# A change to a kernel

A Trainium2 kernel in Tile. Each change is traced through the code before it is run; then its result is given, and at the end why.

## The inputs

From the reference program:

~~~python
D_MODEL = 1024
BATCH = 1
SEQ = 512
DEPTH = 1
CHUNK = 64
EPS = 1e-6
POOL_WINDOWS = (2, 4, 8, 16)
POOL_WIDTH = D_MODEL
POOL_GROUP = POOL_WIDTH // len(POOL_WINDOWS)
LRU_WIDTH = D_MODEL
LRU_BLOCKS = 16
LRU_BLOCK = LRU_WIDTH // LRU_BLOCKS
CONV_WIDTH = 4
LRU_C = 8.0
SB_HEADS = 8
SB_HEAD_DIM = 128
SB_WIDTH = SB_HEADS * SB_HEAD_DIM
Q_BLOCK = 128
N_BRANCH = 3
IN_COLS = POOL_WIDTH + LRU_WIDTH + 3 * SB_WIDTH + N_BRANCH * D_MODEL
D_FF = ((8 * D_MODEL + 3 * 256 - 1) // (3 * 256)) * 256
kernel_name = "hybrid_pool_rglru_stickbreak_block"
_drawn_inputs = setup_inputs
def setup_inputs(seed: int = 0) -> dict:
    key = jax.random.key(seed)
    ks = jax.random.split(key, 24)
    f32 = jnp.float32
    nrm = lambda k, shape, s: jax.random.normal(k, shape, f32) * s
    u = jax.random.uniform(ks[13], (DEPTH, LRU_WIDTH), f32, minval=0.9, maxval=0.999)
    p = u ** (1.0 / LRU_C)
    lru_lambda = jnp.log(p) - jnp.log1p(-p)
    return {
        "x": nrm(ks[0], (BATCH, SEQ, D_MODEL), 1.0),
        "norm_mix": 1.0 + nrm(ks[1], (DEPTH, D_MODEL), 0.02),
        "w_in": nrm(ks[2], (DEPTH, D_MODEL, IN_COLS), D_MODEL ** -0.5),
        "b_gate": nrm(ks[3], (DEPTH, N_BRANCH * D_MODEL), 0.01),
        "w_pool": nrm(ks[4], (DEPTH, len(POOL_WINDOWS), POOL_GROUP, POOL_GROUP), POOL_GROUP ** -0.5),
        "pool_scale": 1.0 + nrm(ks[5], (DEPTH, POOL_WIDTH), 0.1),
        "conv_w": nrm(ks[6], (DEPTH, CONV_WIDTH, LRU_WIDTH), CONV_WIDTH ** -0.5),
        "conv_b": nrm(ks[7], (DEPTH, LRU_WIDTH), 0.01),
        "w_rg": nrm(ks[8], (DEPTH, LRU_BLOCKS, LRU_BLOCK, LRU_BLOCK), LRU_BLOCK ** -0.5),
        "b_rg": nrm(ks[9], (DEPTH, LRU_WIDTH), 0.01),
        "w_ig": nrm(ks[10], (DEPTH, LRU_BLOCKS, LRU_BLOCK, LRU_BLOCK), LRU_BLOCK ** -0.5),
        "b_ig": nrm(ks[11], (DEPTH, LRU_WIDTH), 0.01),
        "lru_lambda": lru_lambda,
        "q_norm": 1.0 + nrm(ks[14], (DEPTH, SB_HEAD_DIM), 0.02),
        "k_norm": 1.0 + nrm(ks[15], (DEPTH, SB_HEAD_DIM), 0.02),
        "w_branch": nrm(ks[16], (DEPTH, N_BRANCH, D_MODEL, D_MODEL), D_MODEL ** -0.5),
        "w_out": nrm(ks[17], (DEPTH, D_MODEL, D_MODEL), D_MODEL ** -0.5),
        "norm_ffn": 1.0 + nrm(ks[18], (DEPTH, D_MODEL), 0.02),
        "w_ffn_gate": nrm(ks[19], (DEPTH, D_MODEL, D_FF), D_MODEL ** -0.5),
        "w_ffn_up": nrm(ks[20], (DEPTH, D_MODEL, D_FF), D_MODEL ** -0.5),
        "w_ffn_down": nrm(ks[21], (DEPTH, D_FF, D_MODEL), D_FF ** -0.5),
    }
def setup_inputs(seed=0):
    import zlib
    import numpy as np
    out = dict(_drawn_inputs(seed))
    spreads = {}
    factors = {'norm_mix': 3.849,
     'b_gate': 8.0,
     'b_rg': 56.405,
     'b_ig': 48.043,
     'q_norm': 8.0,
     'k_norm': 8.0,
     'norm_ffn': 4.571,
     'conv_b': 6.204}
    for name, (base, spread) in spreads.items():
        noise = np.random.default_rng([zlib.crc32(name.encode()), seed]).standard_normal(out[name].shape)
        drawn = base * np.exp(spread * noise) if base else spread * noise
        out[name] = __import__('jax').numpy.asarray(drawn.astype(out[name].dtype))
    for name, factor in factors.items():
        out[name] = (out[name] * factor).astype(out[name].dtype)
    return out
~~~

## The kernel

This version passes the check below. Parts that the changes do not touch are left out, as marked.

~~~python
from contextlib import ExitStack
import concourse.bass as bass
import concourse.tile as tile
from concourse import mybir
from concourse.masks import make_identity
from concourse._compat import with_exitstack
F32 = mybir.dt.float32
F32R = mybir.dt.float32r
BF16 = mybir.dt.bfloat16
AF = mybir.ActivationFunctionType
ALU = mybir.AluOpType
AX = mybir.AxisListType
PSUM = bass.MemoryType.PSUM
P = 128
# ... lines 15 to 29 left out
H = S // 2
AHEAD = 200
PAD = 41
# ... lines 33 to 39 left out
VEC_SIZES = [
    ("norm_mix", 8), ("b_gate", 24), ("pool_scale", 8), ("conv_w", 32), ("conv_b", 8),
    ("b_rg", 8), ("b_ig", 8), ("lru_lambda", 8), ("q_norm", 1), ("k_norm", 1), ("norm_ffn", 8),
]
VOFF = {}
_o = 0
for _n, _s in VEC_SIZES:
    VOFF[_n] = _o
    _o += _s
NV = _o
# ... lines 50 to 55 left out
def layer_kernel(ctx: ExitStack, tc: tile.TileContext, x, xt, vecs, w_in, w_qkv7, w_gate7, w_pool, w_rg, w_ig,
# ... lines 57 to 60 left out
    cst = ctx.enter_context(tc.tile_pool(name="cst", bufs=1))
# ... lines 62 to 78 left out
    def in_order(ap, b=H):
        w = ap.ndim == 3
        if b == H:
            return ap.rearrange("p w (b a) -> p w a b" if w else "p (b a) -> p a b", b=b)
        return ap.rearrange("p (c b a) -> p c a b", a=2, b=b)
    def two(ap, b=H):
        w = ap.ndim == 3
        if b == H:
            return ap.rearrange("p w (a b) -> p w a b" if w else "p (a b) -> p a b", b=b)
        return ap.rearrange("p (c a b) -> p c a b", a=2, b=b)
# ... lines 89 to 103 left out
    def split_w(raw, shape, n, o=0):
# ... lines 105 to 109 left out
        with tc.high_priority(60):
            act(hi, raw, AF.Copy)
            dve.tensor_tensor(lo, raw, hi.bitcast(F32), ALU.subtract)
# ... lines 113 to 122 left out
    def add_gate(br, c):
        add_chunk256(("gate", br, c), w_in, 5120 + br * 1024 + c * 256)
    def add_branch(br, c):
        add_chunk256(("br", br, c), w_branch[br], c * 256)
    def add_pool(g):
        add_chunk256(("pool", g), w_in, g * 256)
    def add_lru(c):
        add_chunk256(("lru", c), w_in, 1024 + c * 256)
# ... lines 131 to 195 left out
    for br in BRANCHES[:2]:
        for c in range(4):
            add_branch(br, c)
# ... lines 199 to 244 left out
    def mm3(ps, lh, ll, rh, rl, start, stop, skip=False, b=H):
        rh, rl = il(rh, b), il(rl, b)
        nc.tensor.matmul(ps, lh, rh, start=start, stop=False, skip_group_check=skip)
        nc.tensor.matmul(ps, lh, rl, start=False, stop=False, skip_group_check=skip)
        nc.tensor.matmul(ps, ll, rh, start=False, stop=stop, skip_group_check=skip)
    def product(a_, b_, ps, half, first, last, ws=(0, 1)):
        for w in ws:
            o = ps[:, w, half * H:(half + 1) * H]
            for k in range(4):
                for n, (a, b) in enumerate(((0, 0), (0, 1), (1, 0))):
                    nc.tensor.matmul(o, a_[a][:, w, k, :], il2(b_[b][:, k, :]),
                                     start=first and n == k == 0,
                                     stop=last and n == 2 and k == 3, skip_group_check=True)
    vt = cst.tile([P, NV], F32, tag="vt", name="vt")
    def vcol(name, i=0):
        o = VOFF[name] + i
        return vt[:, o:o + 1]
    cst.tile([P, PAD], F32, tag="pad", name="pad")
    warm = cst.tile([P, S], BF16, tag="warm", name="warm")
    dve.memset(warm, 1.0)
    idn = cst.tile([P, P], F32, tag="idn", name="idn")
    make_identity(nc, idn)
    ones = cst.tile([P, P], F32, tag="ones", name="ones")
    nc.gpsimd.memset(ones, 1.0)
    mhalf = cst.tile([P, 32], F32, tag="mhalf", name="mhalf")
    nc.gpsimd.memset(mhalf, -0.5)
    def rsqrt(y, ms, n, sfx, t=None, eng=dve):
        if t is None:
            t = cst.tile([P] + list(n), F32, tag="rsq" + sfx[0], name="rsq" + sfx, bufs=2)
        e = mhalf[:, 0:n[0]] if len(n) == 1 else mhalf[:, 0:8].rearrange("p (a b) -> p a b", a=2)
        nc.gpsimd.tensor_tensor(t, ms, e, ALU.pow)
        eng.tensor_tensor(y, t, t, ALU.mult)
        eng.tensor_tensor(y, y, ms, ALU.mult)
        eng.tensor_scalar(y, y, -0.5, 1.5, ALU.mult, ALU.add)
        eng.tensor_tensor(y, y, t, ALU.mult)
    merged = []
    pairs = []
    bg = []
    abg = []
    def nothing():
        pass
    def tick(n=1):
        for _ in range(n):
            if abg:
                abg.pop(0)()
            for _ in range(1 + (len(bg) > 8 and "many" in state)):
                if bg:
                    bg.pop(0)()
    def half_chunk(pss, key, half, rhs, nticks, lo_last=False):
        wh, wl = weights(*key, half)
        if lo_last:
            for lo in range(2):
                for j in range(2):
                    for k in range(4 * half, 4 * half + 4):
                        for w, r in (((wl, 0),) if lo else ((wh, 0), (wh, 1))):
                            nc.tensor.matmul(pss[j], w[:, k % 4, j * P:(j + 1) * P], il(rhs[k][r]),
                                             start=k == 0 and not lo and r == 0,
                                             stop=k == KT - 1 and bool(lo))
            return
        for j in range(2):
            for kk in range(4):
                k = 4 * half + kk
                cs = slice(j * P, (j + 1) * P)
                mm3(pss[j], wh[:, kk, cs], wl[:, kk, cs], rhs[k][0], rhs[k][1],
                    k == 0, k == KT - 1)
            tick(nticks)
    def chunk_psum(key, pool, pair=False):
        nm = "ps_" + "_".join(map(str, key))
        if pool is None:
            return [pmm.tile([P, S], F32, tag="mm", name=nm + f"_{j}") for j in range(2)]
        t = pool.tile([P, 2, S], F32, tag="mm", name=nm)
        return t if pair else [t[:, j, :] for j in range(2)]
    def chan_chunk(key, rhs, nticks=0, pool=None, pair=False):
        pss = chunk_psum(key, pool, pair)
        for half in range(2):
            half_chunk(pss if type(pss) is list else [pss[:, j, :] for j in range(2)], key, half, rhs,
                       nticks)
        return pss
    def merge(br, c, pss, gts):
        for j in range(2):
            if br == BRANCHES[0]:
                if j == 0:
# ... lines 327 to 337 stand in the diff
    gd = {(br, c): dr.tile([2 * P, S], F32, tag=f"gd{br}{c}", name=f"gd{br}{c}")
          for br in range(2) for c in range(4)}
    gd2 = {(cc, j): dr.tile([P, 2, S], F32, tag=f"gd2{cc}{j}", name=f"gd2{cc}{j}")
           for cc in range(2) for j in range(2)}
    yd = [[dr.tile([P, 4, S], F32R, tag=f"yd{p_}{i}", name=f"yd{p_}{i}") for i in range(2)]
          for p_ in "hl"]
    HH = [hp.tile([P, 4, S], F32R, tag=f"HH{i}", name=f"HH{i}") for i in range(2)]
    HL = [hp.tile([P, 4, S], F32R, tag=f"HL{i}", name=f"HL{i}") for i in range(2)]
    hn = [(HH[k // 4][:, k % 4, :], HL[k // 4][:, k % 4, :]) for k in range(KT)]
    qrs = cst.tile([P, 2, 4, 8], F32, tag="qrs", name="qrs")
    qss = cst.tile([P, 4, 8], F32, tag="qss", name="qss")
    invpos = cst.tile([P, 16], F32, tag="invpos", name="invpos")
# ... lines 350 to 355 stand in the diff
        pb = first.enter_context(tc.tile_pool(name="pb", bufs=4, space=PSUM))
        def w4(shape, name, dt=F32):
            return b4(shape, name, "w", dt)
        def t4(shape, name, dt=F32):
            return b4(shape, name, "t", dt)
        wps = pb.tile([P, 2, S], F32, tag="mm", name="warm_ps")
        for i in range(WARM):
            nc.tensor.matmul(wps[:, 0, :], warm[:, 0:P], warm, start=True, stop=True)
        xp = [w4([2, S], f"xt{n}") for n in range(4)]
        xts = [xp[k // 2][:, k % 2, :] for k in range(KT)]
        hu = []
        def load_xt(k):
            nc.sync.dma_start(xts[k], xt[k * P:(k + 1) * P, :])
        def make_h(k):
            t = t4([2, S], f"hu{k}", F32R)
            hh, hl = t[:, 0, :], t[:, 1, :]
            gcol = vcol("norm_mix", k)
            act(hh, xts[k], AF.Copy, scale=gcol)
            dve.scalar_tensor_tensor(hl, xts[k], gcol, hh.bitcast(F32), ALU.mult, ALU.subtract)
            hu.append((hh, hl))
        hi0, lo0 = (t.rearrange("p (a b) -> p a b", a=2) for t in weight_tiles("whi0", "wlo0"))
        raw0 = wp.tile([P, 2, 512], F32, tag="raw", name="raw0")
        ready["first", 0] = hi0, lo0
        src0 = cols(w_in, 0, 2, 5120, 512)
        nc.sync.dma_start(vt, vecs)
        for k in range(2):
            load_xt(k)
            (nc.sync if k else nc.scalar).dma_start(raw0[:, k, :], src0[:, k, :])
            dve.tensor_copy(hi0[:, k, :], raw0[:, k, :])
            dve.tensor_tensor(lo0[:, k, :], raw0[:, k, :], hi0[:, k, :].bitcast(F32), ALU.subtract)
            make_h(k)
        load_xt(2)
        emit_next()
        make_h(2)
        load_xt(3)
        make_h(3)
        load_xt(4)
        emit_next()
        make_h(4)
        for k in range(5, KT):
            load_xt(k)
            make_h(k)
        for i in range(16):
            nc.gpsimd.memset(invpos[:, i:i + 1], 1.0 / (i + 1))
        rx = cst.tile([P, NS], F32, tag="rx", name="rx")
# ... lines 401 to 406 stand in the diff
                t = w4([2, 512], f"xs{sj}")
                nc.sync.dma_start(t, x[sj * P:(sj + 1) * P, :].rearrange("p (e c) -> p e c", e=2))
                for ej in range(2):
                    act(t[:, ej, :], t[:, ej, :], AF.Square, accum_out=ssq[:, sj, ej:ej + 1])
            dve.tensor_tensor(ms, ssq[:, :, 0], ssq[:, :, 1], ALU.add)
            dve.tensor_scalar(ms, ms, 1.0 / D, EPS, ALU.mult, ALU.add)
            rsqrt(rx, ms, (NS,), "a")
        def rms_broadcast():
            ps = pb.tile([P, 2, S], F32, tag="mm", name="rbps")[:, 0, :]
            dg = b4([2, S], "dg")
            for s in range(NS):
                d = dg[:, 0, s * P:(s + 1) * P]
                dve.tensor_scalar(d, idn, rx[:, s:s + 1], None, ALU.mult)
                nc.tensor.matmul(ps[:, s * P:(s + 1) * P], ones, d, start=True, stop=True)
            dve.tensor_copy(rb, ps)
        hf = []
        BT = {}
        BQ = {(i, j): (HH[i][:, :, j * H:(j + 1) * H], HL[i][:, :, j * H:(j + 1) * H])
              for i in range(2) for j in range(2)}
        BQ["11"], BQ["21"], BQ["22"] = BQ[0, 0], BQ[1, 0], BQ[1, 1]
        def norm_h(n):
            t = xp[n]
            for kk in range(2):
                k = 2 * n + kk
                dve.scalar_tensor_tensor(t[:, kk, :], xts[k], vcol("norm_mix", k), rb,
                                         ALU.mult, ALU.mult)
            hf.append(t)
            i, ks = n // 2, slice(2 * (n % 2), 2 * (n % 2) + 2)
            act(HH[i][:, ks, :], t, AF.Copy)
            dve.tensor_tensor(HL[i][:, ks, :], t, HH[i][:, ks, :].bitcast(F32), ALU.subtract)
        def hblk(i, j):
            return [hf[2 * i + n][:, :, j * H:(j + 1) * H] for n in range(2)]
        def diff_h(nm, a, sign, b):
            BT[nm] = mp.tile([P, 4, H], F32, tag="m", name=f"h{nm}")
            for o, p_, q_ in zip(halves(BT[nm]), a(), b()):
                if sign > 0:
                    dve.tensor_tensor(o, p_, q_, ALU.subtract)
                else:
                    dve.scalar_tensor_tensor(o, p_, -1.0, q_, ALU.mult, ALU.subtract)
        def split_t(nm):
            h, l = t4([4, H], f"h{nm}h", F32R), t4([4, H], f"h{nm}l", F32R)
            act(h, BT[nm], AF.Copy)
            dve.tensor_tensor(l, BT[nm], h.bitcast(F32), ALU.subtract)
            BQ[nm] = h, l
        def prepare_t():
            return [lambda: diff_h("T1", lambda: hblk(0, 0), 1, lambda: hblk(0, 1)),
                    lambda: diff_h("T2", lambda: halves(BT["T1"]), -1, lambda: hblk(1, 1)),
                    lambda: diff_h("T3", lambda: hblk(1, 1), 1, lambda: hblk(0, 1)),
                    lambda: diff_h("T4", lambda: halves(BT["T2"]), -1, lambda: hblk(1, 0)),
                    lambda: split_t("T2"), lambda: split_t("T1"), lambda: split_t("T3"), lambda: split_t("T4")]
        def lru_constants():
            dve.tensor_scalar(qg, vcol("q_norm"), QSCALE, None, ALU.mult)
            lam = vt[:, VOFF["lru_lambda"]:VOFF["lru_lambda"] + 8]
            lt = [cst.tile([P, 8], F32, tag=f"lt{i}", name=f"lt{i}") for i in range(5)]
            nlam, eb, ex, s2, acc = lt
            dve.tensor_scalar(nlam, lam, -1.0, None, ALU.mult)
            dve.tensor_tensor(ex, nlam, lam, ALU.min)
            nc.gpsimd.memset(eb, 2.718281828459045)
            nc.gpsimd.tensor_tensor(ex, eb, ex, ALU.pow)
            dve.tensor_scalar(s2, ex, 2.0, None, ALU.add)
            dve.reciprocal(s2, s2)
            dve.tensor_tensor(ex, ex, s2, ALU.mult)
            dve.tensor_tensor(s2, ex, ex, ALU.mult)
            dve.tensor_scalar(acc, s2, 1.0 / 17, 1.0 / 15, ALU.mult, ALU.add)
            for n in (13, 11, 9, 7, 5, 3, 1):
                dve.tensor_tensor(acc, acc, s2, ALU.mult)
                dve.tensor_scalar(acc, acc, 1.0 / n, None, ALU.add)
# ... lines 474 to 481 stand in the diff
                o = two(gt[:, j, :])
                g = in_order(pss[j])
# ... lines 484 to 490 stand in the diff
        bigx = cst.tile([P, 8], F32, tag="bigx", name="bigx")
        def load_lru_weights():
            raw = wp.tile([P, 8, P], F32, tag="raw", name="rawl")
            for n, src in enumerate((w_rg, w_ig)):
                bd = src.rearrange("(t two) i j -> two i t j", two=2)
                for n2 in range(2):
                    q, o = LH[n2], LH[(n + n2) % 2]
                    nc.sync.dma_start(raw[q, :, o], bd[n2])
            hi, lo = w4([8, P], "lwh", F32R), w4([8, P], "lwl", F32R)
            act(hi, raw, AF.Copy)
            dve.tensor_tensor(lo, raw, hi.bitcast(F32), ALU.subtract)
            lw["h"], lw["l"] = hi, lo
# ... lines 503 to 508 stand in the diff
            with tc.high_priority(EARLY):
                for j in range(2):
                    dve.tensor_scalar(two(xc[:, j, :]), in_order(pair[:, j, :]), vcol("conv_w", 24 + 2 * c + j),
                                      vcol("conv_b", 2 * c + j), ALU.mult, ALU.add)
            st = lru[c] = {"xc": xc}
            def conv():
                for d in range(1, 4):
                    for j in range(2):
                        x_, u_ = two(xc[:, j, :]), in_order(u[:, j, :])
                        for o, i in ((x_[:, :, d:], u_[:, :, 0:H - d]), (x_[:, 1, 0:d], u_[:, 0, H - d:])):
                            dve.scalar_tensor_tensor(o, i, vcol("conv_w", 8 * (3 - d) + 2 * c + j), o,
                                                     ALU.mult, ALU.add)
            def split():
                st["h"], st["l"] = b4([2, S], f"xch{c}", "b", F32R), b4([2, S], f"xcl{c}", "b", F32R)
                dve.tensor_copy(st["h"], xc)
                dve.tensor_tensor(st["l"], xc, st["h"].bitcast(F32), ALU.subtract)
                st["r"], st["i"] = b4([2, S], f"lr{c}"), b4([2, S], f"li{c}")
            def gates(j):
                ct = 2 * c + j
                ps = pb.tile([P, 2, S], F32, tag="mm", name=f"lg{c}{j}")
                for n, (w, x_) in enumerate((("h", "h"), ("h", "l"), ("l", "h"))):
                    for n2 in range(2):
                        q = LH[n2]
                        nc.tensor.matmul(ps[:, n2, :], lw[w][q, ct, :], il(st[x_][q, j, :]),
# ... lines 533 to 546 stand in the diff
            def both():
                gates(0)
                gates(1)
            return lambda: early(conv), lambda: early(split), both, tanh
        def lru_exp(cs):
            for c in cs:
# ... lines 553 to 564 stand in the diff
            if c < 2:
                dve.tensor_scalar(t, t, -1.0, 1.0, ALU.mult, ALU.add)
            else:
                act(t, t, AF.Identity, scale=-1.0, bias=1.0)
        def lru_input(c):
            e, s_ = lru[c]["r"], lru[c]["s"]
            dve.scalar_tensor_tensor(s_, e, 1.0, s_, ALU.add, ALU.mult)
            dve.tensor_tensor(s_, s_, lru[c]["i"], ALU.mult)
        def lru_scan(c):
            t, s_ = lru[c]["t"], lru[c]["s"]
            h = lru[c]["i"]
            for j in range(2):
                dve.tensor_tensor_scan(h[:, j, :], t[:, j, :], s_[:, j, :], 0.0, ALU.mult, ALU.add)
            lru[c] = h
        def lru_store(c):
            y = lru.pop(c)
            h, l = b4([2, S], f"yh{c}", "b", F32R), y.bitcast(F32R)
            act(h, y, AF.Copy)
            dve.tensor_tensor(l, y, h.bitcast(F32), ALU.subtract)
            for d, t in zip(yd, (h, l)):
                nc.gpsimd.dma_start(d[c // 2][:, 2 * (c % 2):2 * (c % 2) + 2, :], t)
        lru = {}
        pss = [chunk_psum(("gate", 0, c), pb) for c in range(2)]
        for k in range(KT):
            if k % 2 == 0:
                wh, wl = weights("first", k // 2)
            for w, x_ in ((wh, 0), (wl, 0), (wh, 1)):
                for n in range(4):
                    nc.tensor.matmul(pss[n // 2][n % 2], w[:, k % 2, n * P:(n + 1) * P], il(hu[k][x_]),
                                     start=k == 0 and w is wh and x_ == 0,
                                     stop=k == KT - 1 and x_ == 1)
            if k == 3:
                input_rms()
        bg.append(rms_broadcast)
        bg.extend([lambda n=n: norm_h(n) for n in range(4)])
        bg[2:2] = [lambda: gate_store(0, 0, pss[0], False)]
        bg[4:4] = [lambda: gate_store(0, 1, pss[1], False)]
        pss.append(chan_chunk(("gate", 0, 2), hu, 2, pb))
        bg.append(lambda: gate_store(0, 2, pss[2], False))
        bg.extend([lru_constants, load_lru_weights])
        pss.append(chan_chunk(("gate", 0, 3), hu, 2, pb))
        gate_store(0, 3, pss[3], False)
        tick(len(bg))
        def gate1(c):
            gate_store(1, c, chan_chunk(("gate", 1, c), hn, 1, pb), True)
        def step(*fs):
            bg.append(lambda: [f() for f in fs])
        def of(f, c):
            return lambda: f(c)
        c0, s0, g0, t0 = lru_chunk(0)
        step(c0), step(s0), step(), step()
        c1, s1, g1, t1 = lru_chunk(1)
        step(c1), step(s1), step(g0), step(t0)
        c2, s2, g2, t2 = lru_chunk(2)
        step(of(lru_exp, (0,))), step(c2), step(s2), step(g1)
        gate1(0)
        step(of(lru_decay, 0), t1), step(of(lru_exp, (1,))), step(g2), step(of(lru_input, 0))
        c3, s3, g3, t3 = lru_chunk(3)
        step(c3), step(s3), step(of(lru_decay, 1), of(lru_scan, 0)), step(t2, of(lru_input, 1))
        gate1(1)
        step(of(lru_scan, 1)), step(g3, of(lru_store, 0)), step(t3, of(lru_store, 1)), step(of(lru_exp, (2, 3)))
        gate1(2)
        for f, c in ((lru_decay, 2), (lru_decay, 3), (lru_input, 2)):
            step(of(f, c))
        bg.extend(prepare_t())
        gate1(3)
        def rows(t, i, j):
            return qd[t, i][j * H:(j + 1) * H, :].rearrange("(a p) c -> p a c", p=P)
        def store(t, i, j, r):
            nc.gpsimd.dma_start(rows(t, i, j), r)
        def post(t, i, j, r):
            if t < 2:
                sq = b4([2, 512], f"sq{t}{i}{j}")
                if t == 0:
                    act(sq, r, AF.Square)
                    dve.tensor_reduce(qss[:, 2 * j:2 * j + 2, 4 * i:4 * i + 4],
                                      sq.rearrange("p a (b d) -> p a b d", d=HD), AX.X, ALU.add)
                    store(t, i, j, r)
                    return
                s_ = cst.tile([P, 8], F32, tag="ssq", name=f"ssq{t}{i}{j}", bufs=2)
# ... lines 645 to 650 left out
        def post2(t, i, j, r, s_):
            y = cst.tile([P, 8], F32, tag="krs", name=f"krs{i}{j}", bufs=2)
# ... lines 653 to 655 left out
            for n in range(8):
                act(v[:, n, :], v[:, n, :], AF.Copy, scale=y[:, n:n + 1])
# ... lines 658 to 678 left out
        for t in VKQ:
            ps = {}
            r = {}
            def snap(key, src):
                r[key] = b4([2, 512], f"r{t}{key[0]}{key[1]}")
                with tc.high_priority(EARLY):
                    act(two(r[key]), in_order(src), AF.Copy, scale=-1.0 if key[0] else 1.0)
            def final(key, src):
                v = two(r[key])
                dve.tensor_tensor(v, v, in_order(src), ALU.subtract if key[0] else ALU.add)
# ... lines 689 to 715 left out
        def gate_done(cc, j, t, ps):
            v = two2(t)
            dve.tensor_tensor(v, v, in_order2(ps), ALU.add)
            for w in range(2):
                act(t[:, w, :], t[:, w, :], AF.Sigmoid, scale=-1.0 if j else 1.0,
                    bias=vcol("b_gate", 16 + 2 * (2 * cc + w) + j))
# ... lines 722 to 759 left out
    def split_hl(src, nm):
# ... lines 761 to 763 left out
        dve.tensor_tensor(l, src, h.bitcast(F32), ALU.subtract)
        return h, l
    with ExitStack() as mix:
# ... lines 767 to 784 left out
        def load_pool_weights(h):
            raw = wp.tile([P, 4, 256], F32, tag="raw", name=f"rawp{h}")
            nc.sync.dma_start(raw, w_pool[2 * h:2 * h + 2].rearrange("g (k p) c -> p (g k) c", p=P))
            for g in range(2):
# ... lines 789 to 791 left out
                dve.tensor_tensor(lo, r, hi.bitcast(F32), ALU.subtract)
                pool_w[2 * h + g] = (hi, lo)
        def evac_u(ps, name):
            u = slot(name)
            act(two(u), in_order(ps), AF.Copy)
            return u
        def pool_mean(g, j, u):
# ... lines 799 to 808 left out
            dve.scalar_tensor_tensor(u, prev, 1.0 / w, u, ALU.mult, ALU.subtract)
            pool_p.setdefault(g, []).append(split_hl(u, f"p{g}{j}"))
        def pool_back(g, j):
# ... lines 812 to 819 left out
            sc = vcol("pool_scale", 2 * g + j)
            act(two(yh), in_order(ps), AF.Copy, scale=sc)
            dve.scalar_tensor_tensor(two(yl), in_order(ps), sc, two(yh).bitcast(F32), ALU.mult, ALU.subtract)
# ... lines 823 to 828 left out
        def pool_chunk(g):
            pss = chan_chunk(("pool", g), hn, 1)
            us = [evac_u(pss[j], f"up{g}{j}") for j in range(2)]
# ... lines 832 to 835 left out
        def gate_load(br, c):
            gts = [slot_ld(f"g{br}{c}{j}") for j in range(2)]
            for j in range(2):
                nc.sync.dma_start(gts[j], gd[br, c][j * P:(j + 1) * P, :])
            return gts
        def branch(br, c, rhs):
            gts = gate_load(br, c)
            if br == 0:
                tick()
            merge(br, c, chan_chunk(("br", br, c), rhs, 1), gts)
        ysb = {}
        def head_tasks(h):
            g, j = divmod(h, 4)
            hd = slice(j * HD, (j + 1) * HD)
            st = {}
            def load():
                for t in range(3):
                    r = slot_ld(f"at{h}{t}", (NS, HD))
                    nc.sync.dma_start(r, qd[t, g][:, hd].rearrange("(b p) c -> p b c", p=P))
                    st["raw", t] = r
            def trans():
                for t, gcol in ((0, qg), (1, vcol("k_norm"))):
                    pt = paux.tile([P, S], F32, tag="aux", name=f"pq{h}{t}")
                    for s in range(NS):
                        nc.tensor.transpose(pt[:, s * P:(s + 1) * P], st["raw", t][:, s, :], idn)
                    a = slot_r(f"qkh{h}{t}")
                    b = slot_r(f"qkl{h}{t}")
                    act(a, pt, AF.Copy, scale=gcol)
                    dve.scalar_tensor_tensor(b, pt, gcol, a.bitcast(F32), ALU.mult, ALU.subtract)
                    st[t] = (a, b)
            def vsplit():
                a = slot_r(f"vh{h}", (NS, HD))
                b = slot_r(f"vl{h}", (NS, HD))
                act(a, st["raw", 2], AF.Copy)
                dve.tensor_tensor(b, st["raw", 2], a.bitcast(F32), ALU.subtract)
                st["v"] = a, b
            def scores(a):
                z = pz.tile([P, S], F32, tag="z", name=f"z{h}_{a}")
                qh, ql = st[0]
                kh, kl = st[1]
# ... lines 876 to 884 left out
                for i in ZORDER[a]:
                    _, c0, n = ZSEG[i]
                    cs = slice(c0, c0 + n)
                    zs = in_order(z[:, cs], 64)
                    act(two(K[:, cs], 64), zs, AF.Sigmoid, scale=qrs[:, 1, i, h:h + 1])
                    act(two(A[:, cs], 64), zs, AF.Sigmoid, scale=qrs[:, 0, i, h:h + 1])
# ... lines 891 to 895 left out
                st["A", a] = A
            def wtrans():
                for n, (c0, blocks) in enumerate(((0, [(i, 0) for i in range(4)]),
# ... lines 899 to 901 left out
                    for m, (i, k) in enumerate(blocks):
                        a, zc, _ = ZSEG[i]
                        zc += k * P
                        nc.tensor.transpose(pt[:, m * P:(m + 1) * P], st["A", a][:, zc:zc + P], idn)
                    w = len(blocks) * P
                    act(wth[n][:, c0:c0 + w], pt[:, 0:w], AF.Copy)
                    dve.tensor_tensor(wtl[n][:, c0:c0 + w], pt[:, 0:w],
                                      wth[n][:, c0:c0 + w].bitcast(F32), ALU.subtract)
            def yout():
                ps = paux.tile([P, S], F32, tag="aux", name=f"py{h}")
                vh, vl = st["v"]
# ... lines 913 to 918 left out
                act(two(ysb[h], 64), in_order(ps, 64), AF.Copy)
# ... lines 920 to 923 left out
        def split_y(nm, n, hi, lo, src):
            act(hi, src, AF.Copy)
            dve.tensor_tensor(lo, src, hi.bitcast(F32), ALU.subtract)
            BH[nm][n] = hi, lo
        def first_half(n):
# ... lines 929 to 936 left out
            dve.tensor_tensor(v, y[:, 0:H], y[:, H:S], ALU.subtract)
            split_y("S1", n, *(t[:, n, :] for t in V["S1"]), v)
        def second_half(n):
# ... lines 940 to 943 left out
            dve.scalar_tensor_tensor(v, v, -1.0, y[:, H:S], ALU.mult, ALU.subtract)
            split_y("S2", n, *(t[:, 1, :] for t in hl), v)
        def third_part(n):
            y, b = ysb[n + 4], ysb[n][:, H:S]
            hl = [slot_ld(f"B34{p_}{n}", (2, H), F32R) for p_ in "hl"]
            dve.tensor_tensor(b, y[:, H:S], b, ALU.subtract)
            split_y("S3", n, *(t[:, 0, :] for t in hl), b)
            split_y("S4", n, *(t[:, 1, :] for t in hl), y[:, H:S])
        def fourth_part(n):
            y, v = ysb[n + 4], V["f", n // 2][:, n % 2, :]
            t = slot_r(f"B22{n}", (2, H))
            dve.scalar_tensor_tensor(v, v, -1.0, y[:, 0:H], ALU.mult, ALU.subtract)
            split_y("22", n, t[:, 0, :], t[:, 1, :], v)
        def queue_attention():
            at = (0, 2, 3, 4, 6, 8, 11, 13)
            todo = {}
            for h in range(8):
                for p, f in zip(at, head_tasks(h)):
                    todo.setdefault(PERIOD * h + p + (p > 0), []).append(f)
            for n in range(4):
                todo.setdefault(BT0 + 2 * n, []).append(lambda n=n: first_half(n))
                todo.setdefault(PERIOD * (n + 4) + 16, []).append(lambda n=n: second_half(n))
            for p in range(max(todo) + 1):
                abg.append(lambda fs=todo.get(p, ()): [f() for f in fs])
        load_pool_weights(0)
        queue_attention()
        for g in POOL:
            pool_chunk(g)
        queue_pool_back(POOL[3])
        ylru = []
        for i in range(2):
            yhl = [hp.tile([P, 4, S], F32R, tag=f"{t}{i}", name=f"y{t}{i}") for t in ("HH", "HL")]
            for k2 in range(2):
                for t, d in zip(yhl, yd):
                    nc.gpsimd.dma_start(t[:, 2 * k2:2 * k2 + 2, :], d[i][:, 2 * k2:2 * k2 + 2, :])
            ylru += [tuple(t[:, k, :] for t in yhl) for k in range(4)]
        for c in range(4):
            branch(1, c, ylru)
        hstack.close()
        cor = ctx.enter_context(tc.tile_pool(name="cor", bufs=8, side="right", reuse_waits="tile"))
        def corner(shape, name, dt=F32):
            return cor.tile([P] + shape, dt, tag="r", name=name)
        for c in range(4):
            branch(0, c, ypool)
            if c == 2:
                for u in range(2):
                    for nm, buf in (("11", BY), ("21", BX)):
                        buf[u] = corner([2, 4, P], f"bw{u}{nm}")
                        nc.sync.dma_start(buf[u], bsrc(u, nm))
                    nc.gpsimd.dma_start(BX[u], bsrc(u, "22"), accum_op=ALU.add)
        tick(max(len(bg), len(abg)))
        del state["many"]
    pmms.close()
    fp = ctx.enter_context(tc.tile_pool(name="fp", bufs=4, space=PSUM, reuse_waits="tile"))
    for n in range(2):
        nc.vector.memset(fp.tile([P, 2, S], F32, tag="mm", name=f"skip{n}")[:, 0, 0:1], 0.0)
    mt = [None] * KT
    with ExitStack() as third:
        ap2 = third.enter_context(tc.tile_pool(name="ap2", bufs=4, reuse_waits="tile"))
        bg.extend([lambda n=n: third_part(n) for n in range(4)] + [lambda n=n: fourth_part(n) for n in range(4)])
        gts = {}
        for u in range(2):
            for i in range(2):
                gts[u, i] = ap2.tile([P, 2, S], F32, tag="g", name=f"g2{u}{i}")
                for j in range(2):
                    nc.sync.dma_start(gts[u, i][:, j, :], gd2[u, j][:, i, :])
        lo, hi = slice(0, H), slice(H, S)
        plan = {"11": ("Y", 1, True, 0, lo), "12": ("X", 0, False, None, None),
                "S1": ("X", 1, True, 1, hi), "S2": ("Y", 1, False, 0, hi),
                "S3": ("Y", 1, False, 1, lo), "S4": ("X", 1, False, None, None),
                "22": ("Y", 0, False, None, None)}
        bank, snaps = {}, {}
        def merge7(u, i, ps):
            t, g, c = snaps[u, i], gts[u, i], 2 * u + i
            m = pairs[c]
            with tc.high_priority(60):
                if (u, i) in gated:
                    t = g
                    dve.tensor_tensor(two2(t), two2(g), in_order2(ps), ALU.mult)
# ... lines 1023 to 1029 stand in the diff
            for j in range(2):
                mt[2 * c + j] = h[:, j, :], l[:, j, :]
# ... lines 1032 to 1038 stand in the diff
            if (u, z) not in bank:
                bank[u, z] = fp.tile([P, 2, S], F32, tag="mm", name=f"ps_b{z}{u}")
            ps = bank[u, z]
            ah = weights("b7", u, nm)
            b = BH[nm]
            for w in range(2):
                o = ps[:, w, half * H:(half + 1) * H]
                for k in range(4):
                    for n, (x_, y_) in enumerate(((0, 0), (0, 1), (1, 0))):
                        nc.tensor.matmul(o, ah[x_][:, w, k, :], il2(b[k][y_]), start=first_ and n == k == 0,
                                         stop=n == 2 and k == 3, skip_group_check=True)
            if sn is not None:
                if (u, sn) not in snaps:
                    snaps[u, sn] = ap2.tile([P, 2, S], F32, tag="t", name=f"bt{u}{sn}")
                with tc.high_priority(EARLY):
                    act(two2(snaps[u, sn][:, :, ts_]), in_order2(ps[:, :, hi]), AF.Copy,
                        scale=-1.0 if sn and (u, sn) in gated else 1.0)
            if nm in ("S2", "S3") and (u, sn) in gated:
                gate7(u, sn)
            tick()
            if nm == "S4":
                merge7(u, 0, ps)
            if nm == "22":
                merge7(u, 1, ps)
    late.close()
    with ExitStack() as ffn:
        gp = ffn.enter_context(tc.tile_pool(name="gp", bufs=GBUFS))
        def g4(shape, name, dt=F32):
            return gp.tile([P] + shape, dt, tag="g", name=name)
        def small(name, bufs=1, tag=None, dt=F32):
            return gp.tile([P, S], dt, tag=tag or name, name=name, bufs=bufs)
        onesr = cst.tile([P, P], F32R, tag="onesr", name="onesr")
        act(onesr, ones, AF.Copy)
        sqsum = small("sqsum")
        rb2 = small("rb2")
        x1p = {}
        x1 = []
        h2 = []
        for c in range(4):
            xr = g4([2, S], f"xr{c}")
            nc.sync.dma_start(xr, xt[2 * c * P:(2 * c + 2) * P, :].rearrange("(j p) t -> p j t", p=P))
            if c == 0:
                psh = [chunk_psum(("out", n), fp) for n in range(2)]
                for half in range(2):
                    for n in range(2):
                        half_chunk(psh[n], ("out", n), half, mt, 0, n == half == 0)
            pss = psh[c] if c < 2 else chan_chunk(("out", c), mt, pool=fp)
            hh = g4([2, S], f"h2h{c}", F32R)
            hl = g4([2, S], f"h2l{c}", F32R)
            for j in range(2):
                k = 2 * c + j
                if c % 2 == 0:
                    x1p[c // 2, j] = mp.tile([P, 2, S], F32, tag="m", name=f"x1{c}{j}")
                t = x1p[c // 2, j][:, c % 2, :]
                dve.tensor_tensor(two(t), in_order(pss[j]), two(xr[:, j, :]), ALU.add)
                x1.append(t)
                gcol = vcol("norm_ffn", k)
                act(hh[:, j, :], t, AF.Copy, scale=gcol)
                dve.scalar_tensor_tensor(hl[:, j, :], t, gcol, hh[:, j, :].bitcast(F32), ALU.mult,
                                         ALU.subtract)
                h2.append((hh[:, j, :], hl[:, j, :]))
                if k == 0:
                    act(sqsum, t, AF.Square)
                else:
                    sq = small(f"sq2{k}", 2, "sq2")
                    act(sq, t, AF.Square)
                    dve.tensor_tensor(sqsum, sqsum, sq, ALU.add)
        def rms2():
            sh = small("sqh", 2, "sq2", F32R)
            sl = small("sql", 2, "sq2", F32R)
            act(sh, sqsum, AF.Copy)
            dve.tensor_tensor(sl, sqsum, sh.bitcast(F32), ALU.subtract)
            ps = fp.tile([P, 2, S], F32, tag="mm", name="ps_rms2")[:, 0, :]
            nc.tensor.matmul(ps, onesr, sh, start=True, stop=False)
            nc.tensor.matmul(ps, onesr, sl, start=False, stop=True)
            ms = small("ms2", 2, "sq2")
            t = small("rst2", 2, "sq2")
            dve.tensor_scalar(ms, ps, 1.0 / D, EPS, ALU.mult, ALU.add)
            tc.keep_in_program_order(nc.scalar.preload_act_table_set("natural_log_exp_and_others"))
            act(t, ms, AF.Ln)
            act(t, t, AF.Exp, scale=-0.5)
# ... lines 1120 to 1125 left out
        def norm2(k):
            for j in range(2):
# ... lines 1128 to 1131 left out
                dve.scalar_tensor_tensor(b[:, k % 4, :], x1[k][:, js], vcol("norm_ffn", k),
                                         rb2[:, js], ALU.mult, ALU.mult)
        def split_b(nm, key, which=0):
            h, l = g4([4, H], f"B{which}{nm}h", F32R), g4([4, H], f"B{which}{nm}l", F32R)
            act(h, BN[key], AF.Copy)
            dve.tensor_tensor(l, BN[key], h.bitcast(F32), ALU.subtract)
            B[which, nm] = h, l
        def diff_b(nm, x, y):
            BN[nm] = corner([4, H], f"hn{nm}")
            dve.tensor_tensor(BN[nm], BN[x], BN[y], ALU.subtract)
# ... lines 1142 to 1154 left out
        SUMS = {"S2": (("S3", "11", "21", ALU.subtract), ("S2", "22", "S3", ALU.subtract)),
                "S1": (("S1", "21", "22", ALU.add),),
                "S4": (("S4", "12", "S2", ALU.subtract),)}
# ... lines 1158 to 1185 left out
        def split_a(src, n):
# ... lines 1187 to 1190 left out
            dve.tensor_tensor(l, src, h.bitcast(F32), ALU.subtract)
# ... lines 1192 to 1196 left out
        def split_d2(nm, kh, i, j):
            pin = tc.keep_in_program_order if nm not in ("11", "12") else lambda i: None
# ... lines 1199 to 1203 left out
            for n, src in enumerate(ablk(i, kh, j)):
                ns = slice(2 * n, 2 * n + 2)
                act(h[:, ns, :], src, AF.Copy)
                pin(dve.tensor_tensor(l[:, ns, :], src, h[:, ns, :].bitcast(F32), ALU.subtract))
# ... lines 1208 to 1241 left out
        for c in range(NDIRECT):
# ... lines 1243 to 1247 left out
            for j in range(2):
                sg = small(f"sg{c}{j}", 2, "sq2")
                dve.tensor_tensor(two(sg), in_order(pg[j]), two(rb2), ALU.mult)
                act(sg, sg, AF.Silu)
                dve.tensor_tensor(two(sg), two(sg), in_order(pu[j]), ALU.mult)
# ... lines 1253 to 1255 left out
        for c in range(NDIRECT, NF // 2):
            if c == NF // 2 - 1:
                ah, al = g4([2, S], "ah", F32R), g4([2, S], "al", F32R)
                act(ah, acts[0], AF.Copy)
                dve.tensor_tensor(al, acts[0], ah.bitcast(F32), ALU.subtract)
# ... lines 1261 to 1303 left out
        def in_place(dst, sign, op, other):
            return [lambda kh=kh: [tc.keep_in_program_order(
# ... lines 1306 to 1312 left out
        LATER = {"11": both("12", 1, 0)[1:] + in_place((0, 0), 1.0, ALU.subtract, (0, 1)) + both("S1", 0, 0),
                 "12": in_place((0, 0), -1.0, ALU.subtract, (1, 1)) + both("S2", 0, 0),
                 "S1": in_place((0, 1), -1.0, ALU.add, (1, 1)) + both("S3", 0, 1),
                 "S2": both("S4", 1, 1) + in_place((0, 0), -1.0, ALU.subtract, (1, 0)),
                 "S3": both("22", 0, 0)}
        for e in range(2):
# ... lines 1319 to 1323 left out
            for j in range(4):
# ... lines 1325 to 1328 left out
                if j % 2:
                    with tc.high_priority(EARLY):
                        for t, d in zip(x1[m - 1:m + 1], pds[m - 1:m + 1]):
                            dve.tensor_tensor(two(t), in_order(d), two(t), ALU.add)
# ... lines 1333 to 1347 left out
        def add(q, i, ts_, z, ss):
            t, ps = two2(x1p[q, i][:, :, ts_]), in_order2(XY[q, z][:, :, ss])
            dve.tensor_tensor(t, t, ps, ALU.subtract if i else ALU.add)
        def piece(nm, q, use, ps, half, first, last, ws=(0, 1)):
# ... lines 1352 to 1360 left out
        for nm in DORDER:
# ... lines 1362 to 1364 left out
            for q in range(2):
                if (nm, q) == ("22", 1):
                    make_d(len(dsets))
                    for w, ps in enumerate((XY[1, "y"], XY[0, "x"])):
# ... lines 1369 to 1372 left out
                        dve.tensor_tensor(t, t, in_order2(ps[:, ws, lo]), ALU.subtract)
# ... lines 1374 to 1426 left out
~~~

## The check

Each version is built for the chip and then run in the instruction-level simulator with its race detector on. The run must end, and the outputs must be finite and agree with the reference within bounds. A version can fail by a data race, a semaphore race, a deadlock, NaN or inf, wrong values, a read of memory that it has not written, or a refusal by the build. The simulator fills memory that was never written with NaN and refuses most reads of bytes that still belong to an earlier tile. Tile gives a tile its slot at its first write; tiles of one tag take their slots in the order in which the code first writes them, while other ready work may be reordered; a deadlock over slots is found when the kernel is built.

## Change 1, to the kernel above

~~~diff
--- before.py
+++ after.py
@@ -327,11 +327,11 @@
                     pair = mp.tile([P, 2, S], F32, tag="m", name=f"m{c}")
                     pairs.append(pair)
                 m = pair[:, j, :]
-                dve.tensor_tensor(two(m), in_order(pss[j]), two(gts[j]), ALU.mult)
+                dve.scalar_tensor_tensor(two(m), two(gts[j]), 1.0, in_order(pss[j]), ALU.add, ALU.mult)
                 merged.append(m)
             else:
                 m = merged[2 * c + j]
-                dve.tensor_tensor(two(gts[j]), in_order(pss[j]), two(gts[j]), ALU.mult)
+                dve.scalar_tensor_tensor(two(gts[j]), two(gts[j]), 1.0, in_order(pss[j]), ALU.add, ALU.mult)
                 dve.tensor_tensor(m, m, gts[j], ALU.add)
     qd = {(t, i): dr.tile([S, 512], F32, tag=f"qd{t}{i}", name=f"qd{t}{i}")
           for t in range(3) for i in range(2)}
@@ -350,6 +350,8 @@
     qg = cst.tile([P, 1], F32, tag="qg", name="qg")
     cpos = cst.tile([P, 8], F32, tag="cpos", name="cpos")
     cneg = cst.tile([P, 8], F32, tag="cneg", name="cneg")
+    bhalf = cst.tile([P, 16], F32, tag="bhalf", name="bhalf")
+    brg = cst.tile([P, 8], F32, tag="brg", name="brg")
     with ExitStack() as first:
         ap0 = first.enter_context(tc.tile_pool(name="ap0", bufs=1))
         pools["ap0"] = ap0
@@ -401,6 +403,7 @@
         rbt = b4([2, S], "rb")
         rb = rbt[:, 0, :]
         def input_rms():
+            dve.tensor_scalar(bhalf, vt[:, VOFF["b_gate"]:VOFF["b_gate"] + 16], 0.5, None, ALU.mult)
             ssq = cst.tile([P, NS, 2], F32, tag="ssqa", name="ssqa")
             ms = cst.tile([P, NS], F32, tag="msa", name="msa")
             for sj in range(NS):
@@ -474,8 +477,9 @@
             dve.tensor_tensor(acc, acc, ex, ALU.mult)
             dve.tensor_scalar(nlam, nlam, 0.0, 0.5, ALU.max, ALU.mult)
             dve.tensor_tensor(acc, acc, nlam, ALU.add)
-            dve.tensor_scalar(cpos, acc, 8.0, None, ALU.mult)
-            dve.tensor_scalar(cneg, acc, -16.0, None, ALU.mult)
+            dve.tensor_scalar(cpos, acc, 4.0, None, ALU.mult)
+            dve.tensor_scalar(cneg, acc, -8.0, None, ALU.mult)
+            dve.tensor_scalar(brg, vt[:, VOFF["b_rg"]:VOFF["b_rg"] + 8], 0.5, None, ALU.mult)
         def gate_store(br, c, pss, scaled):
             gt = b4([2, S], f"gt{br}{c}")
             for j in range(2):
@@ -484,7 +488,7 @@
                 if not scaled:
                     dve.tensor_tensor(o, g, two(rb), ALU.mult)
                     g = o
-                act(o, g, AF.Sigmoid, bias=vcol("b_gate", 8 * br + 2 * c + j))
+                act(o, g, AF.Tanh, scale=0.5, bias=bhalf[:, 8 * br + 2 * c + j:8 * br + 2 * c + j + 1])
             nc.gpsimd.dma_start(gd[br, c].rearrange("(j p) t -> p j t", p=P), gt)
         lw = {}
         LH = (slice(0, 64), slice(64, 128))
@@ -503,6 +507,7 @@
             big = vecs[:, VOFF["b_ig"]:VOFF["b_ig"] + 8]
             for n2 in range(2):
                 nc.sync.dma_start(bigx[LH[1 - n2], :], big[LH[n2], :])
+            dve.tensor_scalar(bigx, bigx, 0.5, None, ALU.mult)
         def lru_chunk(c):
             pair = chan_chunk(("lru", c), hn, 1, pb, True)
             u, xc = pair, b4([2, S], f"xc{c}")
@@ -533,14 +538,15 @@
                                          start=n == 0, stop=n == 2)
                 for n2 in range(2):
                     q, o = LH[n2], LH[1 - n2]
-                    act(two(st["r"][q, j, :]), in_order(ps[q, n2, :]), AF.Sigmoid, bias=vcol("b_rg", ct)[q, :])
-                    act(two(st["i"][q, j, :]), in_order(ps[o, n2, :]), AF.Sigmoid, bias=bigx[o, ct:ct + 1])
+                    act(two(st["r"][q, j, :]), in_order(ps[q, n2, :]), AF.Tanh, scale=0.5, bias=brg[q, ct:ct + 1])
+                    act(two(st["i"][q, j, :]), in_order(ps[o, n2, :]), AF.Tanh, scale=0.5, bias=bigx[o, ct:ct + 1])
             def tanh():
                 st["t"] = b4([2, S], f"lt{c}")
-                dve.tensor_tensor(st["i"], st["i"], xc, ALU.mult)
+                dve.scalar_tensor_tensor(st["i"], st["i"], 1.0, xc, ALU.add, ALU.mult)
                 for j in range(2):
                     ct = 2 * c + j
-                    act(st["t"][:, j, :], st["r"][:, j, :], AF.Tanh, scale=cpos[:, ct:ct + 1])
+                    act(st["t"][:, j, :], st["r"][:, j, :], AF.Tanh, scale=cpos[:, ct:ct + 1],
+                        bias=cpos[:, ct:ct + 1])
             def early(f):
                 with tc.high_priority(240):
                     f()
@@ -553,12 +559,10 @@
                 for j in range(2):
                     r = lru[c]["r"][:, j, :]
                     ct = 2 * c + j
-                    e = act(r, r, AF.Exp, scale=cneg[:, ct:ct + 1])
-                    if c >= 2:
-                        tc.keep_in_program_order(e)
+                    act(r, r, AF.Exp, scale=cneg[:, ct:ct + 1], bias=cneg[:, ct:ct + 1])
             for c in cs:
                 lru[c]["s"] = b4([2, S], f"ls{c}")
-                act(lru[c]["s"], lru[c]["t"], AF.Sqrt)
+                act(lru[c]["s"], lru[c]["t"], AF.Sqrt, scale=0.25)
         def lru_decay(c):
             e, t = lru[c]["r"], lru[c]["t"]
             dve.scalar_tensor_tensor(t, e, 1.0, t, ALU.add, ALU.mult)
@@ -1023,7 +1027,7 @@
                 else:
                     dve.tensor_tensor(two2(t), two2(t), in_order2(ps), ALU.add)
                     dve.tensor_tensor(t, t, g, ALU.mult)
-                dve.tensor_tensor(m, m, t, ALU.subtract if i else ALU.add)
+                dve.scalar_tensor_tensor(m, m, 0.5, t, ALU.mult, ALU.subtract if i else ALU.add)
             h, l = corner([2, S], f"mth{c}", F32R), corner([2, S], f"mtl{c}", F32R)
             act(h, m, AF.Copy)
             dve.tensor_tensor(l, m, h.bitcast(F32), ALU.subtract)
@@ -1032,7 +1036,7 @@
         gated = [(0, 0), (0, 1), (1, 0)]
         def gate7(u, i):
             t, m = snaps[u, i], pairs[2 * u + i]
-            dve.tensor_tensor(t, t, gts[u, i], ALU.mult)
+            dve.scalar_tensor_tensor(t, t, 2.0, gts[u, i], ALU.mult, ALU.mult)
             nc.gpsimd.dma_start(m, t, accum_op=ALU.add)
         for u, nm in BORDER:
             z, half, first_, sn, ts_ = plan[nm]
~~~

### Trace

1. Hunks in order.
   - `merge`: branches 0 and 1 become (gate + 1) × PSUM, touching `m`/`gts` in SBUF and `pss` in PSUM.
   - New tiles `bhalf` [P,16] and `brg` [P,8] in `cst`, tags of their own, 64 and 32 bytes per partition.
   - `input_rms`: writes `bhalf` from 16 `b_gate` columns of `vt`.
   - `lru_constants`: `cpos` 8 to 4, `cneg` -16 to -8, writes `brg`.
   - `gate_store`: Sigmoid becomes Tanh with scale 0.5 and bias `bhalf`; the result goes to `gd`.
   - `load_lru_weights`: halves `bigx` in place.
   - `gates`: both Sigmoids become Tanh at 0.5. `tanh()`: (i + 1) × xc, and a bias is added on `st["t"]`.
   - `lru_exp`: a bias is added, a program-order pin is removed, and Sqrt gets scale 0.25.
   - `merge7`: `m` is multiplied by 0.5. `gate7`: `t` is multiplied by 2.

2. Gate algebra. sigmoid(z) = (1 + tanh(z/2))/2. `gate_store` computes tanh(0.5·g + bhalf), with bhalf = b/2, so `gd` holds τ = tanh((g+b)/2). When `scaled` is false, `o = g·rb` is written before the activation and the bias comes after it, so halving both is consistent. In `merge`, (τ+1)·ps = 2·sigmoid·ps. The first branch writes that to `m`; the second forms the same in `gts[j]` and adds it. The pair is exactly twice its old value after both.

3. Does branch 2 restore the scale in every quarter? `gate_done` still uses `AF.Sigmoid` with `vcol("b_gate", 16 + ...)`, so `gd2` holds true gates.
   - (u,i) = (0,0): `gate7` adds 2·t·g by DMA, so m = 2M + 2tg. `merge7` sets t = g·ps and m = 0.5m + t = M + tg + g·ps.
   - (0,1): the snap has scale -1, so m = 2M - 2sg; then 0.5m - g·ps = M - g(s+ps).
   - (1,0): as (0,0).
   - (1,1): not in `gated`, so no `gate7`; t = (s+ps)·g, and 0.5·2M - t = M - t.
   All four reproduce the old values. Can the halving come before the doubled DMA add? The call order is S2/S3 before S4 and 22 if `BORDER` keeps the shape of the old code; `BORDER` is not printed, but both orders of additions were already tied to `m` by tracked accesses, and `gate7` traces as a writer of `m`. A `gate7` traced after its `merge7` would have missed the old `act(h, m, ...)` as well, giving wrong values in the version that passes.

4. `gate7` reads `gts[u, i]` while `merge7` later overwrites it with `t = g`. The vector op of `gate7` precedes it on the same tile, and the access set is unchanged: read t, read gts, write t, then DMA from t into m. No new dependency arises.

5. LRU algebra. Let ρ = tanh(z_r/2), r = (1+ρ)/2. Old t: tanh(8·acc·r). New: tanh(4acc·ρ + 4acc) = tanh(8acc·r). Old decay: exp(-16acc·r). New: exp(-8acc·ρ - 8acc), the same. Input: (ι+1)·xc = 2·i·xc; Sqrt(0.25·t) = 0.5·sqrt(t). In `lru_input`, (e+1)·0.5·sqrt(t)·2·i·xc equals the old product. `lru_decay` reads the unscaled `t`, because Sqrt writes the separate tile `s`, so (e+1)t = 1-a still holds and a = 1 - that.

6. Can Sqrt see a negative number, giving NaN? ρ lies in [-1,1] and acc is positive: ex = exp(-|lam|) is positive, the series terms are positive, and max(-lam,0)·0.5 is not negative. The affine step is one fused multiply-add per the Trainium skill's ScalarE page, so cpos·ρ + cpos is at least 0 even at ρ = -1. Two roundings would also keep |cpos·ρ| at or below cpos. Sqrt(0) is finite, and no divide uses it.

7. Cancellation in 1 + tanh. The absolute error near -1 is about 6e-8. `norm_mix` has factor 3.849, so gate pre-activations have deviation near 4; a gate of 1e-4 loses relative accuracy around 1e-3, but its contribution to the sum is that small too. For r the error enters a multiplied by a small acc, and sqrt(t) only where the input term is tiny. The loss is well under the error of a plausible bound, though the bound itself is not printed.

8. Bias indexing. `bhalf` index 8·br + 2c + j: first 0, middle 8 (br 1, c 0), last 8+6+1 = 15, inside 16 columns; source columns `VOFF["b_gate"]`..+16 match the old `vcol` index. `brg` uses ct = 0..7, eight columns. Partitions: `brg[q, ct:ct+1]` pairs with `ps[q]`, as `vcol(...)[q, :]` did. `bigx[o, ...]` pairs with `ps[o]`, unchanged.

9. Are the new names written before read? `bhalf`: `input_rms()` runs at k == 3 of the first product loop; the first `gate_store` is queued in `bg` after it. `vt` is loaded by `nc.sync.dma_start(vt, vecs)` earlier. `brg`: `lru_constants` is in `bg` and the ticks up to `tick(len(bg))` drain it before `lru_chunk(0)`. `bigx`: two DMAs fill partitions 64-127 and 0-63, both halves, and the multiply over all 128 follows in `load_lru_weights`, drained by the same ticks; `g0` comes later. Tracked tile accesses make the multiply wait on both DMAs and the activations wait on the multiply. It runs once, so there is no double halving.

10. Operand rules. `scalar_tensor_tensor(two(m), two(gts[j]), 1.0, in_order(pss[j]), ...)` has one PSUM tensor input, one SBUF, all [P,2,256], fp32. The second form writes where it reads with the identical pattern. The activations take scale and bias as [P,1] pointers at once; the ScalarE page allows per-partition operands for each. The body of `act` is not printed, but it already receives AP scales and AP biases in separate calls. Tanh into an SBUF tile from PSUM matches the old access.

11. The removed `keep_in_program_order(e)` for c ≥ 2. It kept Exp in program order. Data edges remain: Exp on `r` follows the Tanh reading `r` (write after read), `lru_decay` reads after Exp, and `lru[c]["s"]` is first written in code order. Dropping an edge cannot close a waiting cycle by itself; it may cost table switches. A function missing from the active set would give garbage, but the ScalarE page says the back end inserts a load before every activation needing one.

12. Space: growth is 96 bytes per partition in `cst`; the total cannot be formed from the printed lines. A `pad` tile of 41·4 = 164 bytes in the same pool, with no printed reader, suggests a tuned layout; nothing printed depends on its address.

13. Weighing: the scalings cancel in all four `merge7` cases and in the LRU path. The riskiest new access is `bigx` being halved in place between its DMAs and the gate activations; the full-tile `dve.tensor_scalar(bigx, bigx, 0.5, ...)` in the same function as the DMAs, drained by the ticks up to `tick(len(bg))`, closes it. Remaining doubt lies in unseen space and in the tolerance. The forecast is a pass.

Verdict before the run: it passes the check (chance of passing: 89 in 100).

### Result

The version passed the check. It also gave the right result on a Trainium2 chip.

## Why change 1 passed

A near version read memory that it had not written, or went out of bounds:

~~~text
RuntimeError: Attempt to read data for sbuf tensor bhalf_114 (id: 21) accessed memory that's uninitialized
~~~

From that version to this one:

~~~diff
--- before.py
+++ after.py
@@ -404,4 +404,5 @@
         rb = rbt[:, 0, :]
         def input_rms():
+            dve.tensor_scalar(bhalf, vt[:, VOFF["b_gate"]:VOFF["b_gate"] + 16], 0.5, None, ALU.mult)
             ssq = cst.tile([P, NS, 2], F32, tag="ssqa", name="ssqa")
             ms = cst.tile([P, NS], F32, tag="msa", name="msa")
@@ -458,5 +459,4 @@
                     lambda: split_t("T2"), lambda: split_t("T1"), lambda: split_t("T3"), lambda: split_t("T4")]
         def lru_constants():
-            dve.tensor_scalar(bhalf, vt[:, VOFF["b_gate"]:VOFF["b_gate"] + 16], 0.5, None, ALU.mult)
             dve.tensor_scalar(qg, vcol("q_norm"), QSCALE, None, ALU.mult)
             lam = vt[:, VOFF["lru_lambda"]:VOFF["lru_lambda"] + 8]
~~~

The place that could most easily have broken is the first read of `bhalf`. `gate_store` now passes `bhalf[:, 8 * br + 2 * c + j:...]` as the bias of its Tanh. `bg[2:2] = [lambda: gate_store(0, 0, pss[0], False)]` and the matching line for chunk 1 queue two such calls, each with two of these reads, and the third call is queued by `bg.append(lambda: gate_store(0, 2, ...))`, all before `bg.extend([lru_constants, load_lru_weights])`.

In this version `bhalf` is written at the head of `input_rms()`. That call sits at `if k == 3` of the first product loop, before anything enters `bg`, and after `nc.sync.dma_start(vt, vecs)`.

The near version wrote `bhalf` in `lru_constants` instead. The message names `bhalf_114` as uninitialized; it does not name the reader, which is likely the Tanh of `gate_store(0, 0)`, the first reader in code order. The rule, from the code and the message, is that a write issued later in the code gives an earlier read nothing to wait for.

`brg` may stay in `lru_constants`, because the ticks up to `tick(len(bg))` drain the list before `lru_chunk(0)` and its gates.

The values also hold: `merge` yields twice the old sum, and `m * 0.5` with the doubled `gate7` term restores it. In the LRU, the factor 2 in `(i + 1) * xc` meets the 0.5 from `Sqrt` with scale 0.25.

The trace in hindsight. The forecast was right. Step 9 decided it: it placed the `bhalf` write in `input_rms()` at k == 3, ahead of the queued `gate_store` calls. Steps 3 and 5 closed the scaling in all four `merge7` cases and in the LRU path. The last step ranked the halving of `bigx` as riskiest, while the near version broke at `bhalf`, which step 9 had already closed. Step 3 leaned on `BORDER`, which is left out; step 7 guessed at the bound, and step 12 could not form the space total. The pass settles those three for this version and its inputs, the removed program-order pin of step 11 among what the build accepted.

To carry over. When a constant derived on chip replaces one loaded by DMA, list every reader of the new tile, including those inserted into a deferred task list, and check that its write is issued before the first of them.
